# A change to a kernel

A Trainium2 kernel in Tile. Each change is traced through the code before it is run; then its result is given, and at the end why.

## The inputs

From the reference program:

~~~python
D_MODEL = 2048
BATCH = 1
SEQ = 256
DEPTH = 1
BRANCH_WIDTH = 1024
N_BRANCH = 3
DIL_PAIRS = ((128, 1), (512, 4), (2048, 16))
N_DIL_GROUPS = 3
A_HEADS = 8
A_HEAD_DIM = 128
HY_BANDS = 16
HY_EMB_DIM = 1 + 2 * HY_BANDS
HY_FFN = 64
HY_ORDER = 2
HY_SHORT = 3
HY_TARGET = 1e-2
HY_FAST_PCT = 0.3
HY_SLOW_PCT = 1.5
C_HEADS = 8
C_QK_DIM = 64
C_V_DIM = 128
Q_BLOCK = 128
N_BUCKETS = 32
REL_MAX_DIST = 1024
N_BIAS_HEADS = N_DIL_GROUPS * A_HEADS + C_HEADS
NORM_EPS = 1e-6
NEG = -1e30
A_QKV_COLS = N_DIL_GROUPS * 3 * A_HEADS * A_HEAD_DIM
B_IN_COLS = (HY_ORDER + 1) * BRANCH_WIDTH
C_QKV_COLS = 2 * 2 * C_HEADS * C_QK_DIM + C_HEADS * C_V_DIM
MERGE_COLS = N_BRANCH * D_MODEL
COL_SIZES = (A_QKV_COLS, BRANCH_WIDTH, B_IN_COLS, BRANCH_WIDTH, C_QKV_COLS, BRANCH_WIDTH, MERGE_COLS)
IN_COLS = int(sum(COL_SIZES))
SPLITS = [int(s) for s in np.cumsum(COL_SIZES)[:-1]]
kernel_name = "hybrid_dilated_hyena_diffattn_encoder"
_drawn_inputs = setup_inputs
def setup_inputs(seed: int = 0) -> dict:
    key = jax.random.key(seed)
    ks = jax.random.split(key, 20)
    f32 = jnp.float32
    nrm = lambda k, shape, s: jax.random.normal(k, shape, f32) * s
    return {
        "x": nrm(ks[0], (BATCH, SEQ, D_MODEL), 1.0),
        "norm_g": 1.0 + nrm(ks[1], (DEPTH, D_MODEL), 0.02),
        "final_g": 1.0 + nrm(ks[2], (D_MODEL,), 0.02),
        "w_in": nrm(ks[3], (DEPTH, D_MODEL, IN_COLS), D_MODEL ** -0.5),
        "merge_b": nrm(ks[4], (DEPTH, N_BRANCH, D_MODEL), 0.02),
        "rel_bias": nrm(ks[5], (N_BUCKETS, N_BIAS_HEADS), 0.2),
        "hy_conv": nrm(ks[6], (DEPTH, HY_SHORT, B_IN_COLS), HY_SHORT ** -0.5),
        "hy_w1": nrm(ks[7], (DEPTH, HY_EMB_DIM, HY_FFN), HY_EMB_DIM ** -0.5),
        "hy_b1": nrm(ks[8], (DEPTH, HY_FFN), 0.1),
        "hy_freq": 1.0 + nrm(ks[9], (DEPTH, 2, HY_FFN), 0.05),
        "hy_w2": nrm(ks[10], (DEPTH, HY_FFN, HY_FFN), HY_FFN ** -0.5),
        "hy_b2": nrm(ks[11], (DEPTH, HY_FFN), 0.1),
        "hy_w3": nrm(ks[12], (DEPTH, HY_FFN, HY_ORDER * 2 * BRANCH_WIDTH), 0.05 * HY_FFN ** -0.5),
        "hy_skip": nrm(ks[13], (DEPTH, HY_ORDER, BRANCH_WIDTH), 0.5),
        "diff_lam": nrm(ks[14], (DEPTH, 4, C_QK_DIM), 0.1),
        "diff_g": 1.0 + nrm(ks[15], (DEPTH, C_V_DIM), 0.02),
        "w_proj": nrm(ks[16], (DEPTH, N_BRANCH, BRANCH_WIDTH, D_MODEL), BRANCH_WIDTH ** -0.5),
        "w_out": nrm(ks[17], (DEPTH, D_MODEL, D_MODEL), D_MODEL ** -0.5),
    }
def setup_inputs(seed=0):
    import zlib
    import numpy as np
    out = dict(_drawn_inputs(seed))
    spreads = {}
    factors = {'norm_g': 4.696,
     'final_g': 7.653,
     'merge_b': 8.0,
     'hy_b1': 8.0,
     'hy_freq': 8.0,
     'hy_b2': 8.0,
     'diff_g': 64.0,
     'rel_bias': 3.768}
    for name, (base, spread) in spreads.items():
        noise = np.random.default_rng([zlib.crc32(name.encode()), seed]).standard_normal(out[name].shape)
        drawn = base * np.exp(spread * noise) if base else spread * noise
        out[name] = __import__('jax').numpy.asarray(drawn.astype(out[name].dtype))
    for name, factor in factors.items():
        out[name] = (out[name] * factor).astype(out[name].dtype)
    return out
~~~

## The kernel

This version passes the check below. Parts that the changes do not touch are left out, as marked.

~~~python
import math
from contextlib import ExitStack
import numpy as np
import concourse.bass as bass
import concourse.tile as tile
from concourse import mybir
from concourse._compat import with_exitstack
F32 = mybir.dt.float32
F32R = mybir.dt.float32r
AF = mybir.ActivationFunctionType
OP = mybir.AluOpType
S = 256
D = 2048
KT = 16
BW = 1024
HEADS = 8
NEG = 1e30
EPS = 1e-6
PSUM = bass.MemoryType.PSUM
DRAM = bass.MemoryType.DRAM
TWO_PI = 2.0 * math.pi
MAGIC = 12582912.0
# ... lines 23 to 25 left out
PI_CLAMP = 3.1415925
def _plan():
    cols_a_gate, cols_b, cols_b_gate = 9216, 10240, 13312
    cols_c, cols_c_gate, cols_m = 14336, 17408, 18432
    units = []
    b = lambda kind, c, **k: units.append(dict(kind=kind, lay="b", c=c, **k))
    def a(kind, cols, n, src="w_in", **k):
        nk = 2048 // n
        for t in range(KT // nk):
            units.append(dict(kind=kind, lay="a", cols=cols, n=n, nk=nk, t=t, src=src,
                              last=(t == KT // nk - 1), **k))
    for br, c0 in ((0, cols_a_gate), (1, cols_b_gate)):
        for i in range(8):
            b("gate", c0 + 128 * i, br=br, i=i)
    for qd in range(4):
        for s in range(3):
            for ct in range(2):
                b("conv", cols_b + s * BW + qd * 256 + ct * 128, s=s, qd=qd, ct=ct)
        h0 = 2 * qd
        vc = lambda g, h: g * 3072 + 2048 + h * 128
        a("av", [vc(0, h0), vc(0, h0 + 1), vc(1, h0), vc(1, h0 + 1)], 512, pair=qd, off=0)
        a("av", [vc(2, h0), vc(2, h0 + 1)], 256, pair=qd, off=512)
        for h in (h0, h0 + 1):
            for g in range(3):
                for s in range(2):
                    b("aqk", g * 3072 + s * 1024 + h * 128, h=h, g=g, s=s)
    for i in range(8):
        b("gate", cols_c_gate + 128 * i, br=2, i=i)
    for half in range(2):
        a("cv", [cols_c + 2048 + (4 * half + j) * 128 for j in range(4)], 512, half=half)
        for h in range(4 * half, 4 * half + 4):
            for s in range(2):
                b("cqk", cols_c + s * 1024 + h * 128, h=h, s=s)
    for n in range(3):
        for dp in range(8):
            for j in range(2):
                b("merge", cols_m + n * D + (2 * dp + j) * 128, n=n, d=2 * dp + j)
            units.append(dict(kind="proj", lay="p", n=n, dp=dp))
    for ch in range(4):
        a("out", [ch * 512 + 128 * j for j in range(4)], 512, src="w_out", ch=ch)
    return units
UNITS = _plan()
NU = len(UNITS)
def _stream(w_in, w_proj, w_out):
    ws = np.empty((NU, 128, 2048), w_in.dtype)
    wi = w_in.reshape(KT, 128, -1)
    wo = w_out.reshape(KT, 128, -1)
    wp = w_proj.reshape(3, 8, 128, D)
    for i, u in enumerate(UNITS):
        if u["lay"] == "b":
            ws[i].reshape(128, KT, 128)[:] = wi[:, :, u["c"]:u["c"] + 128].transpose(1, 0, 2)
        elif u["lay"] == "a":
            src = wi if u["src"] == "w_in" else wo
            dst = ws[i].reshape(128, u["nk"], u["n"])
            for j, c in enumerate(u["cols"]):
                dst[:, :, 128 * j:128 * j + 128] = \
                    src[u["t"] * u["nk"]:(u["t"] + 1) * u["nk"], :, c:c + 128].transpose(1, 0, 2)
        else:
            dst = ws[i].reshape(128, 2, 8, 128)
            for j in range(2):
                c = (2 * u["dp"] + j) * 128
                dst[:, j] = wp[u["n"], :, :, c:c + 128].transpose(1, 0, 2)
    return ws
def _order():
    return np.concatenate([np.arange(0, S, 2), np.arange(1, S, 2)])
def _bucket(rel):
    rel = np.asarray(rel)
    nb, me = 16, 8
    n = np.abs(rel)
    nf = np.maximum(n, 1).astype(np.float64)
    large = me + np.floor(np.log(nf / me) / math.log(1024 / me) * (nb - me) + 1e-9).astype(np.int64)
    large = np.minimum(large, nb - 1)
    return (rel > 0) * nb + np.where(n < me, n, large)
def _constants():
    c = {}
    m = np.arange(256) - 127
    d = np.clip(np.concatenate([2 * m - 1, 2 * m, 2 * m + 1]), -255, 255)
    oh = np.zeros((35, 768), np.float32)
    oh[_bucket(d), np.arange(768)] = -1.0
    oh[32] = np.where(np.abs(d) <= 64, 0.0, NEG)
    oh[33] = np.where(d % 4 == 0, 0.0, NEG)
    oh[34] = np.where(d % 16 == 0, 0.0, NEG)
    c["onehot"] = oh
    ind = np.zeros((3, 32), np.float32)
    for g in range(3):
        ind[g, 8 * g:8 * g + 8] = 1.0
    c["tabl"] = ind
    i = np.arange(128)[:, None].astype(np.float64)
    w = 2 * np.pi * (np.arange(128)[None] + 0.5) / 512
# ... lines 115 to 117 left out
    L = S
# ... lines 119 to 125 left out
    c["decay"] = np.ascontiguousarray(
        decay.reshape(2, 128, 4, 256).transpose(2, 1, 0, 3)).astype(np.float32)
    c["ident"] = np.eye(128, dtype=np.float32)
    return c
@with_exitstack
def trunk_kernel(ctx: ExitStack, tc: tile.TileContext, A, out, dbg=None):
    nc = tc.nc
    ctx.enter_context(tc.manual_schedule())
    base = ctx.enter_context(tc.tile_pool(name="base", bufs=1))
    psum = ctx.enter_context(tc.tile_pool(name="psum", bufs=1, space=PSUM))
    dram = ctx.enter_context(tc.tile_pool(name="dram", bufs=1, space=DRAM))
    phase = {}
    raw, hl, acc_of = {}, {}, {}
    def load(i):
        if i < NU:
            raw[i] = base.tile([128, 2048], F32, name=f"raw{i}", tag="raw", bufs=3)
            n = 2 if i < 3 else 1
            for h in range(n):
                c = slice(2048 // n * h, 2048 // n * (h + 1))
                nc.sync.dma_start(raw[i][:, c], A["ws"][i][:, c])
    def split_half(i, h):
        if i >= NU:
            return
        t = base.tile([128, 2, 1024], F32R, name=f"hl{i}_{h}", tag="hl", bufs=4)
        hl[i, h] = t
        src = raw[i][:, 1024 * h:1024 * h + 1024]
        nc.scalar.copy(t[:, 0], src)
        nc.vector.tensor_tensor(t[:, 1], src, t[:, 0].bitcast(F32), op=OP.subtract)
    def k1(name):
        return base.tile([128, 256], F32, name=name, tag="k1", bufs=8)
    def slab(name, shape, dt=F32):
        return base.tile(shape, dt, name=name, tag="slab", bufs=14)
    def k4(name, shape, dt=F32):
        return phase["ab"].tile(shape, dt, name=name, tag="k4", bufs=6)
    ab_ctx = ExitStack()
    phase["ab"] = ab_ctx.enter_context(tc.tile_pool(name="ab", bufs=1))
    ones = base.tile([128, 128], F32, name="ones")
    nc.vector.memset(ones, 1.0)
    eps = base.tile([128, 1], F32, name="eps")
    nc.vector.memset(eps, EPS)
    warm = base.tile([128, 1], F32, name="warm")
    norm_g = base.tile([128, KT], F32, name="norm_g")
    nc.scalar.dma_start(norm_g, A["norm_g"])
    raw[0] = base.tile([128, 2048], F32, name="raw0", tag="raw", bufs=3)
    xt = []
    for c in range(4):
        t = k4(f"xt{c}", [128, 4, 256])
        nc.sync.dma_start(t, A["xT"][:, 4 * c:4 * c + 4, :])
        xt.append(t)
        if c in (0, 2):
            h = slice(512 * c, 512 * c + 1024)
            nc.sync.dma_start(raw[0][:, h], A["ws"][0][:, h])
    for i in (1, 2):
        load(i)
    nc.scalar.activation(warm, eps, AF.Sqrt)
    def const(name, shape, eng=None, tag=None):
        if tag:
            t = base.tile(shape, F32, name=name, tag="k1", bufs=8)
        else:
            t = base.tile(shape, F32, name=name)
        (eng or nc.gpsimd).dma_start(t, A[name])
        return t
    oh = slab("oh", [35, 768])
    nc.gpsimd.dma_start(oh, A["onehot"])
    tabl = const("tabl", [35, 32])
    wps = psum.tile([128, 128], F32, name="wps", tag="pa")
    def warm_up(n):
        for j in range(n):
            nc.tensor.matmul(wps, ones, ones, start=j == 0, stop=j == n - 1)
    warm_up(18)
    ps_strip = psum.tile([32, 2, 512], F32, name="ps_strip", tag="pb")
    for j in range(2):
        nc.tensor.matmul(ps_strip[:, j, 0:384], tabl, oh[:, 384 * j:384 * j + 384], start=True, stop=True)
    warm_up(4)
    sq = [k4(f"sq{j}", [128, 4, 256]) for j in range(2)]
    sq += [slab(f"sq{j}", [128, 4, 256]) for j in (2, 3)]
    for c in range(4):
        nc.gpsimd.tensor_tensor(sq[c], xt[c], xt[c], op=OP.mult)
    for c in (0, 2):
        nc.gpsimd.tensor_tensor(sq[c], sq[c], sq[c + 1], op=OP.add)
    w1 = const("w1", [33, 128], tag="k1")
    zT = const("zT", [33, 256], tag="k1")
    fparam = const("fparam", [128, 4])
    w2 = const("w2", [64, 128], tag="k1")
    dft = slab("dft", [128, 4, 128])
    nc.gpsimd.dma_start(dft, A["dft"])
    idft = const("idft", [128, 4, 128])
    ident = const("ident", [128, 128])
    convw = const("convw", [128, 24, 3])
    merge_b = const("merge_b", [128, 48])
    diff_g = const("diff_g", [128, 1])
    convraw = []
    for j in range(2):
        t = base.tile([128, 260], F32, name=f"convraw{j}")
        nc.vector.memset(t[:, 0:1], 0.0)
        nc.vector.memset(t[:, 258:260], 0.0)
        convraw.append(t)
    xg = []
    for c in range(4):
        for k in range(4):
            if k % 2 == 0:
                t = slab(f"xg{c}_{k}", [128, 2, 512], F32R)
                xg.append(t)
            g = norm_g[:, 4 * c + k:4 * c + k + 1]
            o = t[:, k % 2]
            nc.scalar.activation(o[:, 0:256], xt[c][:, k], AF.Copy, scale=g)
            nc.vector.scalar_tensor_tensor(o[:, 256:512], xt[c][:, k], g, o[:, 0:256].bitcast(F32),
                                           op0=OP.mult, op1=OP.subtract)
        if c % 2 == 0:
            split_half(0, c // 2)
    hT = base.tile([128, KT, 512], F32R, name="hT")
    rstd = base.tile([128, 256], F32, name="rstd")
    def stats_sum():
        for a, b in ((sq[0], sq[2]), (sq[0][:, 0:2], sq[0][:, 2:4]), (sq[0][:, 0], sq[0][:, 1])):
            nc.vector.tensor_tensor(a, a, b, op=OP.add)
        return sq[0][:, 0]
    def stats_rstd(tot):
        pst = psum.tile([128, 256], F32, name="pst", tag="pa")
        nc.tensor.matmul(pst, ones, tot, start=True, stop=True)
        std = k1("std")
        nc.scalar.activation(std, pst, AF.Sqrt, scale=1.0 / D, bias=eps)
        nc.vector.reciprocal(rstd, std)
    def t_norm():
        t = {}
        for c in range(10):
            if c >= 2:
                j = c - 2
                hi, lo = hT[:, 2 * j:2 * j + 2, 0:256], hT[:, 2 * j:2 * j + 2, 256:512]
                nc.vector.tensor_tensor(lo, t[j], hi.bitcast(F32), op=OP.subtract)
            if 1 <= c < 9:
                j = c - 1
                nc.scalar.copy(hT[:, 2 * j:2 * j + 2, 0:256], t[j])
            if c < 8:
                t[c] = k4(f"hf{c}", [128, 2, 256])
                for k in range(2):
                    nc.vector.scalar_tensor_tensor(t[c][:, k], xt[c // 2][:, 2 * (c % 2) + k],
                                                   norm_g[:, 2 * c + k:2 * c + k + 1], rstd,
                                                   op0=OP.mult, op1=OP.mult)
            yield
    strips = dram.tile([32, 3, 256], F32, name="strips")
    def t_strips():
        st = k4("strip_sb", [32, 2, 384])
        nc.scalar.copy(st, ps_strip[:, :, 0:384])
        nc.gpsimd.dma_start(strips.rearrange("h s m -> h (s m)"), st.rearrange("h a m -> h (a m)"))
        yield
    hidHL = base.tile([128, 256], F32R, name="hidHL")
    dftHL = base.tile([128, 2, 4, 128], F32R, name="dftHL")
    idftHL = base.tile([128, 2, 4, 128], F32R, name="idftHL")
    def sine(ps, j, name):
        arg = k1(name + "a")
        nc.vector.tensor_scalar(arg, ps, fparam[:, 2 * j:2 * j + 1], fparam[:, 2 * j + 1:2 * j + 2],
                                op0=OP.add, op1=OP.mult)
        kk = k1(name + "k")
        nc.vector.tensor_scalar(kk, arg, 1.0 / TWO_PI, MAGIC, op0=OP.mult, op1=OP.add)
        nc.vector.tensor_scalar(kk, kk, MAGIC, None, op0=OP.subtract)
        for cst in (_C1, _C2, _C3):
            nc.vector.scalar_tensor_tensor(arg, kk, -cst, arg, op0=OP.mult, op1=OP.add)
        nc.vector.tensor_scalar(arg, arg, PI_CLAMP, -PI_CLAMP, op0=OP.min, op1=OP.max)
        yield
        o = k1(name + "s")
        nc.scalar.activation(o, arg, AF.Sin)
        return o
    def t_hidden():
        ps = psum.tile([128, 256], F32, name="ps_h1", tag="pb")
        nc.tensor.matmul(ps, w1, zT, start=True, stop=True)
        h1 = yield from sine(ps, 0, "h1")
        yield
        ps = psum.tile([128, 256], F32, name="ps_h2", tag="pb")
        nc.tensor.matmul(ps, w2, h1[0:64], start=True, stop=True)
        h2 = yield from sine(ps, 1, "h2")
        nc.scalar.copy(hidHL, h2)
        nc.vector.tensor_tensor(hidHL[64:128], h2[64:128], hidHL[64:128].bitcast(F32), op=OP.subtract)
        yield
        nc.scalar.copy(dftHL[:, 0], dft)
        nc.vector.tensor_tensor(dftHL[:, 1], dft, dftHL[:, 0].bitcast(F32), op=OP.subtract)
        nc.scalar.copy(idftHL[:, 0], idft)
        nc.vector.tensor_tensor(idftHL[:, 1], idft, idftHL[:, 0].bitcast(F32), op=OP.subtract)
        yield
    def mm3(o, lh, ll, rh, rl, start, stop):
        nc.tensor.matmul(o, lh, rh, start=start, stop=False)
        nc.tensor.matmul(o, lh, rl, start=False, stop=False)
        nc.tensor.matmul(o, ll, rh, start=False, stop=stop)
    def split2(x, nm):
        hi = slab(nm + "hi", [128, 2, 2, 256], F32R)
        lo = slab(nm + "lo", [128, 2, 2, 256], F32R)
        nc.scalar.copy(hi, x)
        nc.vector.tensor_tensor(lo, x, hi.bitcast(F32), op=OP.subtract)
        return hi, lo
    def forward(xh, xl, zname):
        ps = psum.tile([128, 2, 2, 256], F32, name="ps_f" + zname, tag="pb")
        for par in range(2):
            for f in range(2):
                mm3(ps[:, par, f], dftHL[:, 0, 2 * par + f], dftHL[:, 1, 2 * par + f],
                    xh(par, f), xl(par, f), True, True)
        ev = phase["ab"].tile([128, 2, 256], F32, name="ev" + zname, tag="ev", bufs=1)
        nc.scalar.copy(ev, ps[:, 0])
        z = k4(zname, [128, 2, 2, 256])
        nc.vector.tensor_tensor(z[:, :, 0], ev, ps[:, 1], op=OP.add)
        nc.vector.tensor_tensor(z[:, :, 1], ev, ps[:, 1], op=OP.subtract)
        return z
    decay = {}
    G = {}
    def filt_load(qd, o):
        w3 = k4(f"w3_{qd}_{o}", [128, 2, 256])
        nc.gpsimd.dma_start(w3, A["w3"][qd, o])
        sk = k1(f"sk{qd}_{o}")
        nc.gpsimd.dma_start(sk[0:1], A["skip"][o:o + 1, 256 * qd:256 * qd + 256])
        if o == 0:
            dc = phase["ab"].tile([128, 2, 256], F32, name=f"dc{qd}", tag="dc", bufs=1)
            nc.gpsimd.dma_start(dc, A["decay"][qd])
            decay[qd] = dc
        return w3, sk
    def t_filter(qd, o):
# ... lines 339 to 348 left out
        ps = psum.tile([128, 2, 2, 256], F32, name=f"ps_ef{qd}_{o}", tag="pb")
# ... lines 350 to 362 left out
    U = {}
    def spectra(z, g, nm):
        p1 = z
        p2 = k4("p2" + nm, [128, 2, 2, 256])
        nc.vector.tensor_tensor(p2, z, g[:, ::-1], op=OP.mult)
        nc.vector.tensor_tensor(p1, z, g, op=OP.mult)
        yield
        nc.vector.tensor_tensor(p1[:, 0], p1[:, 0], p1[:, 1], op=OP.subtract)
        nc.vector.tensor_tensor(p1[:, 1], p2[:, 0], p2[:, 1], op=OP.add)
        nc.vector.tensor_tensor(p2[:, 0], p1[:, :, 0], p1[:, :, 1], op=OP.add)
        nc.vector.tensor_tensor(p2[:, 1], p1[:, :, 0], p1[:, :, 1], op=OP.subtract)
        yield
        return p2
    def t_hyena(qd):
        yield
        ps = psum.tile([128, 2, 2, 256], F32, name=f"ps_t{qd}", tag="pb")
# ... lines 379 to 386 left out
        x1 = phase["ab"].tile([128, 2, 256], F32, name=f"x1_{qd}", tag="x1", bufs=1)
# ... lines 388 to 394 left out
        ps = psum.tile([128, 2, 256], F32, name=f"ps_i{qd}", tag="pb")
# ... lines 396 to 409 left out
        ps = psum.tile([128, 2, 256], F32, name=f"ps_o{qd}", tag="pb")
# ... lines 411 to 419 left out
    QK, V = {}, {}
# ... lines 421 to 423 left out
    ABIAS = {}
    def load_abias(h):
        t = phase["ab"].tile([128, 6, 128], F32, name=f"ab{h}", tag="ab", bufs=2)
        nc.gpsimd.dma_start(t[:, 0:3], toeplitz(h, 0, 3))
        nc.gpsimd.dma_start(t[:, 3:5], toeplitz(8 + h, 1, 2, 8 * 768))
        ABIAS[h] = t
    def t_attn_a(h):
# ... lines 431 to 433 left out
        lg = psum.tile([128, 2, 512], F32, name=f"lg{h}", tag="pa")
# ... lines 435 to 439 left out
        P = k4(f"P{h}", [128, 2, 512])
        mx = base.tile([128, 2], F32, name=f"mx{h}", tag="mx", bufs=2)
        sm = base.tile([128, 2], F32, name=f"sm{h}", tag="sm", bufs=2)
# ... lines 443 to 454 left out
        rc = base.tile([128, 2], F32, name=f"rc{h}", tag="rc", bufs=2)
# ... lines 456 to 461 left out
        pt = psum.tile([128, 8, 128], F32, name=f"pt{h}", tag="pa")
# ... lines 463 to 475 left out
        av = psum.tile([128, 2, 128], F32, name=f"av{h}", tag="pa")
# ... lines 477 to 486 left out
    CBIAS = {}
    def load_cbias(h):
        t = phase["c"].tile([128, 3, 128], F32, name=f"cb{h}", tag="cb", bufs=2)
        nc.gpsimd.dma_start(t, toeplitz(24 + h, 0, 3))
        CBIAS[h] = t
    nlam = base.tile([128, 1], F32, name="nlam")
    def lam_init():
# ... lines 494 to 500 left out
        e = base.tile([128, 2], F32, name="lam_e")
# ... lines 502 to 505 left out
    def t_attn_c(h):
        qk, v, cb = QK["c", h], V["c", h // 4], CBIAS[h]
        v0 = 128 * (h % 4)
        lg = psum.tile([128, 2, 2, 256], F32, name=f"clg{h}", tag="pa")
# ... lines 510 to 514 left out
        P = phase["c"].tile([128, 2, 2, 256], F32, name=f"cP{h}", tag="cP", bufs=1)
        mx = base.tile([128, 4], F32, name=f"cmx{h}", tag="cmx", bufs=2)
        sm = base.tile([128, 4], F32, name=f"csm{h}", tag="csm", bufs=2)
# ... lines 518 to 526 left out
        rc = base.tile([128, 2, 2], F32, name=f"crc{h}", tag="crc", bufs=2)
        nc.vector.reciprocal(rc, sm.rearrange("p (a b) -> p a b", a=2))
        nc.vector.tensor_tensor(rc[:, :, 1], rc[:, :, 1], nlam.to_broadcast([128, 2]), op=OP.mult)
        for qt in range(2):
            nc.vector.tensor_scalar(P[:, qt, 0], P[:, qt, 0], rc[:, qt, 0:1], None, op0=OP.mult)
            nc.vector.scalar_tensor_tensor(P[:, qt, 0], P[:, qt, 1], rc[:, qt, 1:2], P[:, qt, 0],
                                           op0=OP.mult, op1=OP.add)
        if h + 2 < HEADS:
            load_cbias(h + 2)
        yield "late"
        pt = psum.tile([128, 2, 256], F32, name=f"cpt{h}", tag="pa")
        for kt in range(2):
            for qt in range(2):
                nc.tensor.transpose(pt[:, kt, 128 * qt:128 * qt + 128],
                                    P[:, qt, 0, 128 * kt:128 * kt + 128], ident)
        PT = phase["c"].tile([128, 2, 2, 256], F32R, name=f"cPT{h}", tag="cPT", bufs=1)
        nc.scalar.copy(PT[:, 0], pt)
        nc.vector.tensor_tensor(PT[:, 1], pt, PT[:, 0].bitcast(F32), op=OP.subtract)
        yield "late"
        av = psum.tile([128, 2, 128], F32, name=f"cav{h}", tag="pa")
# ... lines 547 to 552 left out
    CO = {}
    def t_cnorm():
        co = CO["o"]
        ms = base.tile([128, 16], F32, name="ms")
        ps = psum.tile([128, 16], F32, name="ps_ms", tag="pb")
        prev = None
        for hp in range(5):
            if prev is not None:
                for j in range(4):
                    c = 4 * (hp - 1) + j
                    nc.tensor.matmul(ps[:, c:c + 1], prev[:, j // 2, 128 * (j % 2):128 * (j % 2) + 128],
                                     ones[:, 0:1], start=True, stop=True)
            if hp < 4:
                prev = phase["c"].tile([128, 2, 256], F32, name=f"csq{hp}", tag="qkc", bufs=3)
                nc.scalar.activation(prev, co[:, 2 * hp:2 * hp + 2], AF.Square)
                yield
        nc.scalar.activation(ms, ps, AF.Sqrt, scale=1.0 / 128, bias=eps)
        nc.vector.reciprocal(ms, ms)
        nc.vector.tensor_scalar(ms, ms, 1.0 - (0.8 - 0.6 * math.exp(0.0)), None, op0=OP.mult)
        yield
        for j in range(2):
            pb = psum.tile([128, 8, 128], F32, name=f"ps_bc{j}", tag="pb")
            for c in range(8):
                cc = 8 * j + c
                nc.tensor.transpose(pb[:, c], ms[:, cc:cc + 1].to_broadcast([128, 128]), ident)
            b = br[2][j].rearrange("p h i -> p (h i)")
            cj = co[:, 4 * j:4 * j + 4].rearrange("p h i -> p (h i)")
# ... lines 580 to 582 left out
    BHL = {}
    def t_bsplit(n, alloc):
        tiles = []
        for j in range(4):
            t = alloc(f"bhl{n}_{j}", [128, 2, 512], F32R)
            src = br[n][j // 2][:, 2 * (j % 2):2 * (j % 2) + 2]
            nc.scalar.copy(t[:, :, 0:256], src)
            nc.vector.tensor_tensor(t[:, :, 256:512], src, t[:, :, 0:256].bitcast(F32), op=OP.subtract)
            tiles.append(t)
            BHL[n] = tiles
            yield
    def slab2(name, shape, dt=F32):
        return phase["n"].tile(shape, dt, name=name, tag="slab2", bufs=6)
    br = [[], [], []]
    y = []
    yHL = []
    sg = {}
    xres = []
    fin = {}
    acc_a = {}
    def new_acc(i, j=0):
        t = psum.tile([128, 512], F32, name=f"acc{i}_{j}", tag="acc", bufs=4)
        return t
    def mm_unit(i, h, ms=(0, 1)):
        u = UNITS[i]
        t = hl[i, h]
        if u["lay"] in "bp":
            if u["lay"] == "p":
                acc = acc_of[i, h] = new_acc(i, h)
                ks, first, last = range(8), True, True
            else:
                if h == 0:
                    acc_of[i] = new_acc(i)
                acc = acc_of[i]
                ks, first, last = range(8 * h, 8 * h + 8), h == 0, h == 1
            for j, kt in enumerate(ks):
                if u["lay"] == "p":
                    m = BHL[u["n"]][kt // 2][:, kt % 2]
                elif i < i_conv:
                    m = xg[kt // 2][:, kt % 2]
                else:
                    m = hT[:, kt]
                nc.tensor.matmul(acc, t[:, 0, 128 * j:128 * j + 128], m,
                                 start=first and j == 0, stop=False)
                nc.tensor.matmul(acc[:, 0:256], t[:, 1, 128 * j:128 * j + 128], m[:, 0:256],
                                 start=False, stop=last and j == 7)
        else:
            n, nk = u["n"], u["nk"]
            if u["t"] == 0 and h == 0 and 0 in ms:
                acc_a["cur"] = [new_acc(i, m) for m in range(2)]
            acc = acc_a["cur"]
            for j in range(nk // 2):
                kt = u["t"] * nk + h * (nk // 2) + j
                src = yHL[kt // 2][:, kt % 2] if u["kind"] == "out" else hT[:, kt]
                wh, wl = t[:, 0, n * j:n * j + n], t[:, 1, n * j:n * j + n]
                for m in ms:
                    xh, xl = src[:, 128 * m:128 * m + 128], src[:, 256 + 128 * m:384 + 128 * m]
                    o = acc[m][:, 0:n]
                    nc.tensor.matmul(o, xh, wh, start=kt == 0, stop=False)
                    nc.tensor.matmul(o, xh, wl, start=False, stop=False)
                    nc.tensor.matmul(o, xl, wh, start=False, stop=kt == KT - 1)
            acc_of[i] = acc
    def half_b(acc, nm, scale=1.0):
        t = base.tile([128, 256], F32, name="eb" + nm, tag="eb", bufs=2)
        if scale == 1.0:
            nc.scalar.copy(t, acc[:, 256:512])
        else:
            nc.scalar.mul(t, acc[:, 256:512], scale)
        return t
    def summed(acc, nm, dst, scale=1.0):
        eb = half_b(acc, nm, scale)
        if scale == 1.0:
            nc.vector.tensor_tensor(dst, acc[:, 0:256], eb, op=OP.add)
        else:
            nc.vector.scalar_tensor_tensor(dst, acc[:, 0:256], scale, eb, op0=OP.mult, op1=OP.add)
    tasks = {"a": [], "b": []}
    queued = []
    place = {"a": None, "b": None}
    def ev_gate(i, u):
        if u["i"] % 4 == 0:
            br[u["br"]].append(slab(f"br{u['br']}_{u['i']}", [128, 4, 256]))
        d = br[u["br"]][u["i"] // 4][:, u["i"] % 4]
        summed(acc_of[i], f"{i}", d)
        if i < i_conv:
            nc.vector.tensor_tensor(d, d, rstd, op=OP.mult)
        yield
        nc.scalar.activation(d, d, AF.Silu)
    def ev_conv(i, u):
        eb = half_b(acc_of[i], f"{i}")
        cr = convraw[i % 2]
        ct = u["s"] * 8 + u["qd"] * 2 + u["ct"]
        v129 = cr[:, 1:259].rearrange("p (a b) -> p a b", a=2)[:, ::-1, 0:128]
        v130 = cr.rearrange("p (a b) -> p a b", a=2)
        p2 = lambda x: x.rearrange("p (a b) -> p a b", a=2)
        nc.vector.tensor_tensor(v129, p2(acc_of[i][:, 0:256]), p2(eb), op=OP.add)
        yield
        uu = k1(f"u{i}")
        nc.scalar.activation(p2(uu), v129, AF.Copy, scale=convw[:, ct, 1:2])
        yield
        nc.vector.scalar_tensor_tensor(p2(uu), v130[:, :, 0:128], convw[:, ct, 0:1], p2(uu),
                                       op0=OP.mult, op1=OP.add)
        nc.vector.scalar_tensor_tensor(p2(uu), v130[:, :, 1:129], convw[:, ct, 2:3], p2(uu),
                                       op0=OP.mult, op1=OP.add)
# ... lines 686 to 696 left out
        acc = acc_of[i]
# ... lines 698 to 711 left out
    def ev_aqk(i, u):
# ... lines 713 to 726 left out
        if g == 2 and sd == 1:
            tasks["a"].append(t_attn_a(h))
    def put_q(i, d, scale):
        rev = lambda x: x.rearrange("p (a i) -> p a i", a=2)[:, :, ::-1]
        p2 = lambda x: x.rearrange("p (a i) -> p a i", a=2)
        eb = half_b(acc_of[i], f"{i}", scale)
        nc.vector.scalar_tensor_tensor(rev(d), p2(acc_of[i][:, 0:256]), scale, p2(eb),
                                       op0=OP.mult, op1=OP.add)
    def ev_cv(i, u):
        if not u["last"]:
            return
        vh, vl = V["c", u["half"]] = [slab(f"cv{u['half']}_{j}", [128, 2, 512], F32R) for j in range(2)]
        acc = acc_of[i]
        for m in range(2):
            nc.scalar.copy(vh[:, m], acc[m])
            nc.vector.tensor_tensor(vl[:, m], acc[m], vh[:, m].bitcast(F32), op=OP.subtract)
            yield
    def ev_cqk(i, u):
# ... lines 745 to 747 left out
        if u["s"] == 0:
            qk = QK["c", h] = phase["c"].tile([128, 6, 256], F32R, name=f"qkc{h}", tag="qkc", bufs=3)
# ... lines 750 to 772 left out
    def ev_merge(i, u):
        sg[u["n"], u["d"]] = k1(f"mg{i}")
        summed(acc_of[i], f"{i}", sg[u["n"], u["d"]])
        yield
        if u["n"]:
            sigmoid(u["n"], u["d"])
    def sigmoid(n, d):
        nc.scalar.activation(sg[n, d], sg[n, d], AF.Sigmoid, bias=merge_b[:, 16 * n + d:16 * n + d + 1])
    def ev_proj(i, u):
# ... lines 782 to 787 left out
        for j in range(2):
# ... lines 789 to 797 left out
            if n == 2:
# ... lines 799 to 801 left out
                nc.scalar.copy(o[:, 0:256], yd)
                nc.vector.tensor_tensor(o[:, 256:512], yd, o[:, 0:256].bitcast(F32), op=OP.subtract)
            yield
    def add_out(i, ch, m):
        c = 512 * (ch % 2)
        x = xres[m][ch // 2][:, c:c + 512]
        nc.vector.tensor_tensor(x, acc_of[i][m], x, op=OP.add)
        nc.scalar.activation(fin["sq"], x, AF.Square, accum_out=fin["ss"][m][:, ch:ch + 1])
        nc.vector.tensor_tensor(x, x, fin["g"][ch // 2][:, c:c + 512], op=OP.mult)
    def ev_out(i, u):
        if not u["last"]:
            return
        for m in range(2):
            add_out(i, u["ch"], m)
            yield
    EV = dict(gate=ev_gate, conv=ev_conv, av=ev_av, aqk=ev_aqk, cv=ev_cv, cqk=ev_cqk,
              merge=ev_merge, proj=ev_proj, out=ev_out)
    def step(q):
        while tasks[q]:
            try:
                place[q] = next(tasks[q][0])
                return
            except StopIteration:
                tasks[q].pop(0)
        place[q] = None
    def drain(q):
        while tasks[q]:
            step(q)
    tasks["b"] += [t_strips(), t_norm(), t_hidden(), t_filter(0, 0)]
    first = {}
    for i, u in enumerate(UNITS):
        first.setdefault((u["kind"], u.get("br"), u.get("n") if u["kind"] in ("merge",) else None), i)
    i_conv = first["conv", None, None]
    i_cgate = first["gate", 2, None]
# ... lines 836 to 839 left out
    for i in range(NU):
# ... lines 841 to 843 left out
        if i == i_c:
# ... lines 845 to 847 left out
            phase["c"] = c_ctx.enter_context(tc.tile_pool(name="c", bufs=1))
            CO["o"] = phase["c"].tile([128, 8, 256], F32, name="co")
            for h in range(2):
                load_cbias(h)
            lam_init()
            tasks["b"].append(t_bsplit(0, slab))
        if i == i_n[0] + 18:
            drain("a")
            c_ctx.close()
            phase["n"] = n_ctx.enter_context(tc.tile_pool(name="n", bufs=1))
            tasks["b"].append(t_bsplit(1, slab2))
        if i == i_n[1] + 10:
            tasks["b"].append(t_bsplit(2, slab))
        if i == i_out:
            for m in range(2):
                xres.append([])
                for j in range(2):
                    t = slab2(f"xres{m}_{j}", [128, 1024])
                    nc.gpsimd.dma_start(t, A["x"][m][:, 1024 * j:1024 * j + 1024])
                    xres[m].append(t)
                fin.setdefault("ss", []).append(base.tile([128, 4], F32, name=f"ss{m}"))
            fin["g"] = []
            for j in range(2):
                t = slab(f"fing{j}", [128, 1024])
                nc.gpsimd.dma_start(t, bass.AP(tensor=A["final_g"].tensor,
                                               offset=A["final_g"].offset + 1024 * j,
                                               ap=[[0, 128], [1, 1024]]))
                fin["g"].append(t)
            fin["sq"] = phase["n"].tile([128, 512], F32, name="fsq")
            nc.scalar.activation(fin["sq"][:, 0:1], eps, AF.Sqrt)
        if i < 3:
            evs = []
        elif i < 5:
            evs = [2 * (i - 3), 2 * (i - 3) + 1]
        else:
            evs = [i - 1]
        evs = [EV[UNITS[e]["kind"]](e, UNITS[e]) for e in evs]
        for e in evs:
            next(e, None)
        split_half(i + 1, 0)
        for e in evs:
            next(e, None)
        split_half(i + 1, 1)
        for e in evs:
            for _ in e:
                pass
        load(i + 3)
        if i >= NU - 2:
            continue
        mm_unit(i, 0)
        if i == 2:
            stats_rstd(total_sq)
        late = [q for q in "ab" if place[q] == "late"]
        if i > 2:
            for q in "ab":
                if q not in late:
                    step(q)
        mm_unit(i, 1)
        for q in late:
            step(q)
        for q, t in queued:
            tasks[q].append(t)
        del queued[:]
        if i == 1:
            total_sq = stats_sum()
    for m in range(2):
        st = base.tile([128, 4], F32, name=f"st{m}")
        nc.vector.tensor_reduce(st[:, 0:1], fin["ss"][m][:, 0:3], axis=mybir.AxisListType.X, op=OP.add)
        nc.vector.tensor_scalar(st[:, 0:1], st[:, 0:1], 1.0 / D, EPS, op0=OP.mult, op1=OP.add)
        for i in (NU - 2, NU - 1):
            for h in range(2):
                mm_unit(i, h, (m,))
        o0, o1 = xres[m]
        for j in range(2):
            c = slice(512 + 256 * j, 768 + 256 * j)
            nc.vector.tensor_tensor(o1[:, c], acc_of[NU - 1][m][:, 256 * j:256 * j + 256], o1[:, c], op=OP.add)
        nc.scalar.activation(fin["sq"][:, 0:256], o1[:, 512:768], AF.Square, accum_out=st[:, 1:2])
        nc.vector.scalar_tensor_tensor(fin["sq"][:, 256:512], o1[:, 768:1024], 1.0, o1[:, 768:1024],
                                       op0=OP.mult, op1=OP.mult, accum_out=st[:, 2:3])
        nc.vector.tensor_tensor(st[:, 3:4], st[:, 1:2], st[:, 2:3], op=OP.add)
        nc.scalar.activation(st[:, 3:4], st[:, 3:4], AF.Sqrt, scale=1.0 / D, bias=st[:, 0:1])
        rs = st[:, 3:4]
        nc.vector.reciprocal(rs, rs)
        nc.scalar.activation(o0[:, 0:512], o0[:, 0:512], AF.Copy, scale=rs)
        nc.scalar.activation(o0[:, 512:896], o0[:, 512:896], AF.Copy, scale=rs)
        nc.vector.tensor_scalar(o1[:, 0:512], o1[:, 0:512], rs, None, op0=OP.mult)
        nc.sync.dma_start(out[m][:, 1024:1536], o1[:, 0:512])
        nc.vector.tensor_scalar(o0[:, 896:1024], o0[:, 896:1024], rs, None, op0=OP.mult)
        nc.vector.scalar_tensor_tensor(o1[:, 512:1024], o1[:, 512:1024], rs, fin["g"][1][:, 512:1024],
                                       op0=OP.mult, op1=OP.mult)
        nc.scalar.dma_start(out[m][:, 0:512], o0[:, 0:512])
        nc.sync.dma_start(out[m][:, 512:1024], o0[:, 512:1024])
        nc.scalar.dma_start(out[m][:, 1536:2048], o1[:, 512:1024])
    n_ctx.close()
def _arrays(x, norm_g, final_g, w_in, merge_b, rel_bias, hy_conv, hy_w1, hy_b1, hy_freq, hy_w2, hy_b2,
            hy_w3, hy_skip, diff_lam, diff_g, w_proj, w_out):
    a = _constants()
    pi = _order()
    x2 = x[0]
    a["ws"] = _stream(w_in[0], w_proj[0], w_out[0])
    a["xT"] = x2[pi].T.reshape(KT, 128, S).transpose(1, 0, 2)
    a["x"] = x2[pi].reshape(2, 128, D)
    a["norm_g"] = norm_g[0].reshape(KT, 128).T
    a["final_g"] = final_g
    a["merge_b"] = merge_b[0].reshape(48, 128).T
    a["tabl"] = np.concatenate([rel_bias, a["tabl"]], 0)
    a["convw"] = hy_conv[0].reshape(3, 24, 128).transpose(2, 1, 0)
    a["w1"] = np.concatenate([hy_w1[0]] * 2, 1)
    a["w2"] = np.concatenate([hy_w2[0]] * 2, 1)
    fp = np.stack([hy_b1[0], hy_freq[0, 0], hy_b2[0], hy_freq[0, 1]], 1)
    a["fparam"] = np.concatenate([fp, fp], 0)
    w3 = hy_w3[0].reshape(64, 2, 2, 4, 256).transpose(3, 1, 0, 2, 4)
    a["w3"] = np.concatenate([w3, w3], 2)
    a["skip"] = hy_skip[0]
    a["lamp"] = diff_lam[0]
    a["diff_g"] = diff_g[0].reshape(128, 1)
    return {k: np.ascontiguousarray(v) for k, v in a.items()}
def kernel(**inputs):
    import concourse.bacc as bacc
    from concourse.bass_utils import run_bass_kernel_spmd
    arrays = _arrays(**{k: np.asarray(v) for k, v in inputs.items()})
    nc = bacc.Bacc("TRN2", target_bir_lowering=False, num_devices=1)
    aps, feed = {}, {}
    for k, v in arrays.items():
        aps[k] = nc.dram_tensor(f"in_{k}", v.shape, mybir.dt.from_np(v.dtype), kind="ExternalInput").ap()
        feed[f"in_{k}"] = v
    o = nc.dram_tensor("out_0", (S, D), F32, kind="ExternalOutput").ap()
# ... lines 975 to 977 left out
    r = run_bass_kernel_spmd(nc, [feed], core_ids=[0])
    return r.results[0]["out_0"].reshape(1, S, D)
~~~

## The check

Each version is built for the chip and then run in the instruction-level simulator with its race detector on. The run must end, and the outputs must be finite and agree with the reference within bounds. A version can fail by a data race, a semaphore race, a deadlock, NaN or inf, wrong values, a read of memory that it has not written, or a refusal by the build. The simulator fills memory that was never written with NaN and refuses most reads of bytes that still belong to an earlier tile. Tile gives a tile its slot at its first write; tiles of one tag take their slots in the order in which the code first writes them, while other ready work may be reordered; a deadlock over slots is found when the kernel is built.

## Change 1, to the kernel above

~~~diff
--- before.py
+++ after.py
@@ -66,12 +66,20 @@
     return units
 UNITS = _plan()
 NU = len(UNITS)
+NS = 4
 def _stream(w_in, w_proj, w_out):
     ws = np.empty((NU, 128, 2048), w_in.dtype)
     wi = w_in.reshape(KT, 128, -1)
     wo = w_out.reshape(KT, 128, -1)
     wp = w_proj.reshape(3, 8, 128, D)
+    for q in range(NS):
+        dst = ws[q].reshape(128, NS, 4, 128)
+        for j in range(NS):
+            c = UNITS[j]["c"]
+            dst[:, j] = wi[4 * q:4 * q + 4, :, c:c + 128].transpose(1, 0, 2)
     for i, u in enumerate(UNITS):
+        if i < NS:
+            continue
         if u["lay"] == "b":
             ws[i].reshape(128, KT, 128)[:] = wi[:, :, u["c"]:u["c"] + 128].transpose(1, 0, 2)
         elif u["lay"] == "a":
@@ -139,18 +147,20 @@
     def load(i):
         if i < NU:
             raw[i] = base.tile([128, 2048], F32, name=f"raw{i}", tag="raw", bufs=3)
-            n = 2 if i < 3 else 1
+            n = 2 if i < NS else 1
             for h in range(n):
                 c = slice(2048 // n * h, 2048 // n * (h + 1))
                 nc.sync.dma_start(raw[i][:, c], A["ws"][i][:, c])
-    def split_half(i, h):
-        if i >= NU:
-            return
-        t = base.tile([128, 2, 1024], F32R, name=f"hl{i}_{h}", tag="hl", bufs=4)
-        hl[i, h] = t
-        src = raw[i][:, 1024 * h:1024 * h + 1024]
+    def split_part(i, h, c):
+        if (i, h) not in hl:
+            hl[i, h] = base.tile([128, 2, 1024], F32R, name=f"hl{i}_{h}", tag="hl", bufs=4)
+        t = hl[i, h][:, :, c]
+        src = raw[i][:, 1024 * h:1024 * h + 1024][:, c]
         nc.scalar.copy(t[:, 0], src)
         nc.vector.tensor_tensor(t[:, 1], src, t[:, 0].bitcast(F32), op=OP.subtract)
+    def split_half(i, h):
+        if i < NU:
+            split_part(i, h, slice(0, 1024))
     def k1(name):
         return base.tile([128, 256], F32, name=name, tag="k1", bufs=8)
     def slab(name, shape, dt=F32):
@@ -165,18 +175,20 @@
     nc.vector.memset(eps, EPS)
     warm = base.tile([128, 1], F32, name="warm")
     norm_g = base.tile([128, KT], F32, name="norm_g")
-    nc.scalar.dma_start(norm_g, A["norm_g"])
+    nc.sync.dma_start(norm_g, A["norm_g"])
     raw[0] = base.tile([128, 2048], F32, name="raw0", tag="raw", bufs=3)
-    xt = []
-    for c in range(4):
-        t = k4(f"xt{c}", [128, 4, 256])
-        nc.sync.dma_start(t, A["xT"][:, 4 * c:4 * c + 4, :])
-        xt.append(t)
-        if c in (0, 2):
-            h = slice(512 * c, 512 * c + 1024)
-            nc.sync.dma_start(raw[0][:, h], A["ws"][0][:, h])
+    xt = [k4(f"xt{c}", [128, 4, 256]) for c in range(4)]
+    def load_x(c, k0=0, k1=4):
+        nc.sync.dma_start(xt[c][:, k0:k1], A["xT"][:, 4 * c + k0:4 * c + k1, :])
+    for j in range(2):
+        load_x(0, 2 * j, 2 * j + 2)
+        c = slice(512 * j, 512 * j + 512)
+        nc.sync.dma_start(raw[0][:, c], A["ws"][0][:, c])
+    nc.sync.dma_start(raw[0][:, 1024:2048], A["ws"][0][:, 1024:2048])
     for i in (1, 2):
+        load_x(i)
         load(i)
+    load_x(3)
     nc.scalar.activation(warm, eps, AF.Sqrt)
     def const(name, shape, eng=None, tag=None):
         if tag:
@@ -185,24 +197,18 @@
             t = base.tile(shape, F32, name=name)
         (eng or nc.gpsimd).dma_start(t, A[name])
         return t
+    ident = const("ident", [128, 128])
     oh = slab("oh", [35, 768])
     nc.gpsimd.dma_start(oh, A["onehot"])
     tabl = const("tabl", [35, 32])
     wps = psum.tile([128, 128], F32, name="wps", tag="pa")
-    def warm_up(n):
-        for j in range(n):
-            nc.tensor.matmul(wps, ones, ones, start=j == 0, stop=j == n - 1)
-    warm_up(18)
+    for j in range(16):
+        nc.tensor.matmul(wps, ones, ones, start=j == 0, stop=j == 15)
     ps_strip = psum.tile([32, 2, 512], F32, name="ps_strip", tag="pb")
-    for j in range(2):
-        nc.tensor.matmul(ps_strip[:, j, 0:384], tabl, oh[:, 384 * j:384 * j + 384], start=True, stop=True)
-    warm_up(4)
-    sq = [k4(f"sq{j}", [128, 4, 256]) for j in range(2)]
-    sq += [slab(f"sq{j}", [128, 4, 256]) for j in (2, 3)]
-    for c in range(4):
-        nc.gpsimd.tensor_tensor(sq[c], xt[c], xt[c], op=OP.mult)
-    for c in (0, 2):
-        nc.gpsimd.tensor_tensor(sq[c], sq[c], sq[c + 1], op=OP.add)
+    def strip_products():
+        for j in range(2):
+            nc.tensor.matmul(ps_strip[:, j, 0:384], tabl, oh[:, 384 * j:384 * j + 384],
+                             start=True, stop=True)
     w1 = const("w1", [33, 128], tag="k1")
     zT = const("zT", [33, 256], tag="k1")
     fparam = const("fparam", [128, 4])
@@ -210,7 +216,6 @@
     dft = slab("dft", [128, 4, 128])
     nc.gpsimd.dma_start(dft, A["dft"])
     idft = const("idft", [128, 4, 128])
-    ident = const("ident", [128, 128])
     convw = const("convw", [128, 24, 3])
     merge_b = const("merge_b", [128, 48])
     diff_g = const("diff_g", [128, 1])
@@ -220,28 +225,35 @@
         nc.vector.memset(t[:, 0:1], 0.0)
         nc.vector.memset(t[:, 258:260], 0.0)
         convraw.append(t)
-    xg = []
-    for c in range(4):
-        for k in range(4):
-            if k % 2 == 0:
-                t = slab(f"xg{c}_{k}", [128, 2, 512], F32R)
-                xg.append(t)
-            g = norm_g[:, 4 * c + k:4 * c + k + 1]
-            o = t[:, k % 2]
-            nc.scalar.activation(o[:, 0:256], xt[c][:, k], AF.Copy, scale=g)
-            nc.vector.scalar_tensor_tensor(o[:, 256:512], xt[c][:, k], g, o[:, 0:256].bitcast(F32),
-                                           op0=OP.mult, op1=OP.subtract)
-        if c % 2 == 0:
-            split_half(0, c // 2)
+    xg = [slab(f"xg{j}", [128, 2, 512], F32R) for j in range(8)]
+    def split_x(k):
+        g = norm_g[:, k:k + 1]
+        o = xg[k // 2][:, k % 2]
+        x = xt[k // 4][:, k % 4]
+        nc.scalar.activation(o[:, 0:256], x, AF.Copy, scale=g)
+        nc.vector.scalar_tensor_tensor(o[:, 256:512], x, g, o[:, 0:256].bitcast(F32),
+                                       op0=OP.mult, op1=OP.subtract)
+    split_x(0)
+    split_part(0, 0, slice(0, 512))
+    for k in (1, 2, 3):
+        split_x(k)
+    split_part(0, 0, slice(512, 1024))
+    split_half(0, 1)
     hT = base.tile([128, KT, 512], F32R, name="hT")
     rstd = base.tile([128, 256], F32, name="rstd")
-    def stats_sum():
-        for a, b in ((sq[0], sq[2]), (sq[0][:, 0:2], sq[0][:, 2:4]), (sq[0][:, 0], sq[0][:, 1])):
-            nc.vector.tensor_tensor(a, a, b, op=OP.add)
-        return sq[0][:, 0]
-    def stats_rstd(tot):
+    sq = base.tile([128, 2, 2], F32, name="sq")
+    tok = {}
+    def stats_load(j):
+        tok[j] = k4(f"tok{j}", [128, 1024])
+        nc.sync.dma_start(tok[j], A["x"][j // 2][:, 1024 * (j % 2):1024 * (j % 2) + 1024])
+    def stats_square(j):
+        nc.scalar.activation(tok[j], tok[j], AF.Square, accum_out=sq[:, j // 2, j % 2:j % 2 + 1])
+    def stats_rstd():
+        tot = base.tile([128, 2], F32, name="tot")
+        nc.vector.tensor_tensor(tot, sq[:, :, 0], sq[:, :, 1], op=OP.add)
         pst = psum.tile([128, 256], F32, name="pst", tag="pa")
-        nc.tensor.matmul(pst, ones, tot, start=True, stop=True)
+        for m in range(2):
+            nc.tensor.transpose(pst[:, 128 * m:128 * m + 128], tot[:, m:m + 1].to_broadcast([128, 128]), ident)
         std = k1("std")
         nc.scalar.activation(std, pst, AF.Sqrt, scale=1.0 / D, bias=eps)
         nc.vector.reciprocal(rstd, std)
@@ -606,7 +618,18 @@
     def mm_unit(i, h, ms=(0, 1)):
         u = UNITS[i]
         t = hl[i, h]
-        if u["lay"] in "bp":
+        if i < NS:
+            for j in (2 * h, 2 * h + 1):
+                if i == 0:
+                    acc_of[j] = new_acc(j)
+                acc = acc_of[j]
+                for k in range(4):
+                    c = slice(512 * (j % 2) + 128 * k, 512 * (j % 2) + 128 * k + 128)
+                    m = xg[2 * i + k // 2][:, k % 2]
+                    nc.tensor.matmul(acc, t[:, 0, c], m, start=i == 0 and k == 0, stop=False)
+                    nc.tensor.matmul(acc[:, 0:256], t[:, 1, c], m[:, 0:256],
+                                     start=False, stop=i == NS - 1 and k == 3)
+        elif u["lay"] in "bp":
             if u["lay"] == "p":
                 acc = acc_of[i, h] = new_acc(i, h)
                 ks, first, last = range(8), True, True
@@ -875,15 +898,20 @@
                 fin["g"].append(t)
             fin["sq"] = phase["n"].tile([128, 512], F32, name="fsq")
             nc.scalar.activation(fin["sq"][:, 0:1], eps, AF.Sqrt)
-        if i < 3:
+        if i < NS:
             evs = []
-        elif i < 5:
-            evs = [2 * (i - 3), 2 * (i - 3) + 1]
+        elif i == NS:
+            evs = [0, 1]
+        elif i == NS + 1:
+            evs = [2, 3, 4]
         else:
             evs = [i - 1]
         evs = [EV[UNITS[e]["kind"]](e, UNITS[e]) for e in evs]
         for e in evs:
             next(e, None)
+        if i < NS - 1:
+            for k in range(4 * i + 4, 4 * i + 8):
+                split_x(k)
         split_half(i + 1, 0)
         for e in evs:
             next(e, None)
@@ -892,13 +920,19 @@
             for _ in e:
                 pass
         load(i + 3)
+        if i in (0, 1):
+            stats_load(2 * i)
+            stats_load(2 * i + 1)
+        if i in (2, 3):
+            stats_square(2 * i - 4)
+            stats_square(2 * i - 3)
         if i >= NU - 2:
             continue
         mm_unit(i, 0)
-        if i == 2:
-            stats_rstd(total_sq)
+        if i == 1:
+            strip_products()
         late = [q for q in "ab" if place[q] == "late"]
-        if i > 2:
+        if i > NS - 1:
             for q in "ab":
                 if q not in late:
                     step(q)
@@ -908,8 +942,8 @@
         for q, t in queued:
             tasks[q].append(t)
         del queued[:]
-        if i == 1:
-            total_sq = stats_sum()
+        if i == NS - 1:
+            stats_rstd()
     for m in range(2):
         st = base.tile([128, 4], F32, name=f"st{m}")
         nc.vector.tensor_reduce(st[:, 0:1], fin["ss"][m][:, 0:3], axis=mybir.AxisListType.X, op=OP.add)
~~~

### Trace

1. Hunks in order.
- `NS = 4`; `_stream` repacks ws[0..3]: ws[q] holds K tiles 4q..4q+3 for the first four gate column blocks.
- `load` halves the DMA for i < 4. `split_part` is a column-sliced split on tag "hl".
- `norm_g` moves to the sync queue. The x and raw0 loads are reordered into pieces (tags "k4", "raw").
- `ident` is loaded first on gpsimd. The warm-up is 16 matmuls on `wps`. `strip_products` is deferred (`ps_strip`, tag "pb"). The old gpsimd `sq` tiles (two k4, two slab) are gone.
- The eight `xg` slabs are handled by `split_x`.
- New `sq` [128,2,2], `tok` (four k4 tiles) and `tot` [128,2]. `stats_rstd` uses two transposes into `pst` (tag "pa").
- `mm_unit` gets an i < 4 branch over four acc banks.
- The loop gets new `evs`, `split_x`, stats calls, a `strip_products` call, tasks stepped from i = 4, and `stats_rstd` at i = 3.

2. Host layout. `dst = ws[q].reshape(128, NS, 4, 128)` puts block j, tile k at column 512j+128k. The source `wi[4q:4q+4, :, c:c+128].transpose(1,0,2)` is (128,4,128), matching `dst[:, j]`. UNITS[0..3] are gates of branch 0 and carry "c". The kernel reads half h = j//2 at `512 * (j % 2) + 128 * k`. For j = 3, k = 2 that is 1024+768 = 1792, and the host gives 1536+256 = 1792. The moving operand `xg[2 * i + k // 2][:, k % 2]` is K tile 4i+k. The layouts agree.

3. Are all `xg` tiles written before use? K tiles 0..3 are split before the loop. At i = 0, k = 4..7; at i = 1, 8..11; at i = 2, 12..15. `mm_unit(i)` reads 4i..4i+3: unit 1 reads 4..7, written at i = 0, and unit 3 reads 12..15, written at i = 2. `norm_g` and `xt` are written by DMAs earlier in code. Every read has a writer.

4. Does `split_part` recreate a tile? `(0, 0)` is created on the first call and filled on 0:512, then reused on 512:1024. `split_half(0, 1)` covers the other tile. Hi and lo of all 1024 columns are written. raw0 is loaded as 0:512, 512:1024, 1024:2048, which is complete. For hl with four slots, hl[2,*] at i = 1 wants hl[0,*], last read by `mm_unit(0)` at i = 0; hl[3,*] at i = 2 wants hl[1,*], read at i = 1.

5. PSUM groups. At i = 0, h = 0 opens acc 0 and 1, and h = 1 opens acc 2 and 3. Each is [128,512] F32 = 2048 B, one bank. `start=i == 0 and k == 0` fires once per bank and covers all 512 columns. Four groups are open together; the Trainium skill's PSUM page says a `first_mm` clears bits over its own bank and written quadrants only, so distinct banks keep the partial sums. The last matmul at i = 3, k = 3 has stop. `wps`, `pst` and `ps_strip` use other tags.

6. Evacuation and acc slots. Tag "acc" has four slots. i = 4: evs [0, 1] read acc0 and acc1 before `mm_unit(4)` takes one. i = 5: evs [2, 3, 4] run, and `mm_unit(5)` takes a freed bank. i = 6: evs [5]. No unit is skipped or repeated. br[0] gains a slab at unit 0 and another at unit 4; 2 and 3 index `br[0][0]`. "eb" has two slots with three gates, but each eb is read in the same `summed` call that writes it. `rstd` is written at the end of i = 3, before the first `d * rstd` at i = 4.

7. Statistics values. `tok[j]` is rows m = j//2, columns 1024(j%2) onward of `A["x"]`, and squares go to `sq[:, m, j%2]`. i = 2 squares 0 and 1; i = 3 squares 2 and 3. All four columns exist before `tot`. Transposing broadcast `tot[:, m]` gives pst[p, 128m+i] = tot[i, m] on every partition. Rows follow `x2[pi]`, the same order as the columns of `xT`. `scale=1.0 / D` and `eps` are kept. `ident` is loaded earlier by gpsimd. Both transposes are F32 into PSUM, disjoint columns, nothing accumulated.

8. k4 slots: six. xt0..3 hold four until `t_norm`; tok0 and tok1 take the rest at i = 0. `stats_load(2)` stands at i = 1, while `stats_square(0)` stands at i = 2. Is there a cycle? The tok2 DMA on sync waits for the tok0 square on ACT. Before that square ACT needs xt3 and raw2, raw3. The sync order is ..., xt3, load(3), tok0, tok1, load(4), tok2, tok3, load(5). All of those are ahead of tok2. hl[3,*] needs PE's `mm_unit(1)`, whose inputs are also ahead. tok3 waits likewise for the tok1 square. Then load(5) follows, first needed for split_half(5) at i = 4. No edge returns to tok2.

9. Could tok2 be tied to xt0's slot, whose last read needs `rstd` and so tok2? Slots come from a free pool. The earlier code supports this: after xt0..3, sq0, sq1, a fixed rotation would tie `strip_sb` to xt0, although `t_norm` follows it on queue b, and hf0 to xt1 before its last read. So tok2 takes the slot the square releases. What remains is whether `manual_schedule` lets ACT pass a sync DMA that waits for a slot; under the stated rule other ready work may proceed.

10. Slab slots: oh, dft, eight xg make ten of 14, and br0 adds two; two earlier sq slabs are gone. oh is released after `strip_products` at i = 1. `ps_strip` is then read by `t_strips` at i = 4, and ps_h1 on "pb" comes later. k1 still has w1, zT, w2, std. Base grows by tens of bytes.

11. Queue b starts one trip later. `t_strips` at i = 4, `t_norm` c = 0..9 at i = 5..14, `t_hidden` from i = 15. `i_conv` is 16, so `hT` is complete two trips before its first read. Later deadlines of queue b depend on lines left out (ev_conv, t_filter, t_hyena, the loop's head); no claim is made on them.

12. Operand legality: the Square ACTIVATE is in place with a [128,1] accumulator output, as `add_out` has it on SBUF; the [128,2] add reads step-2 SBUF columns on VectorE. GpSimd now runs no elementwise work on `xt`. The removed gpsimd squares leave no reader of the old tiles, since `stats_sum` and `total_sq` are gone too.

13. Weighing: layout, accumulation, evacuation order and statistics all close. The riskiest new access is the first write of tok2 with six k4 tiles live; it closes by `stats_square(0)`, which depends on nothing queued behind it on sync. The small residue is strict builder ordering and the one-trip shift. The forecast is that the version should pass.

Verdict before the run: it passes the check (chance of passing: 77 in 100).

### Result

The version passed the check. It also gave the right result on a Trainium2 chip.

## Why change 1 passed

A near version read memory that it had not written, or went out of bounds:

~~~text
RuntimeError: Attempt to read data for sbuf tensor rstd_168 (id: 42) accessed memory that's uninitialized
~~~

From that version to this one:

~~~diff
--- before.py
+++ after.py
@@ -929,6 +929,4 @@
         if i >= NU - 2:
             continue
-        if i == NS:
-            stats_rstd()
         mm_unit(i, 0)
         if i == 1:
@@ -945,4 +943,6 @@
             tasks[q].append(t)
         del queued[:]
+        if i == NS - 1:
+            stats_rstd()
     for m in range(2):
         st = base.tile([128, 4], F32, name=f"st{m}")
~~~

Spreading the matmuls of the first four gates over trips 0 to 3 puts the first evacuation, that of gates 0 and 1, at trip `NS` = 4. There `evs = [0, 1]` runs ahead of `mm_unit(i, 0)`, and the first `next(e, None)` on each gate executes `nc.vector.tensor_tensor(d, d, rstd, op=OP.mult)`. The only writer of `rstd` is `nc.vector.reciprocal(rstd, std)` inside `stats_rstd()`. This version calls it under `if i == NS - 1:`, at the end of trip 3. By then the squares of trips 2 and 3 have filled all four columns of `sq`, and the write precedes the gates' reads in code order.

The near version called it under `if i == NS:`, just before `mm_unit(i, 0)`. That is still trip 4, but after the loops over `evs`. Gates 0 and 1 therefore read `rstd` before any instruction had written it, and Tile cannot derive a dependency on a write that comes later in the code. The message names exactly that tensor: `sbuf tensor rstd_168`, `uninitialized`.

The deciding rule is that a read must follow its writer in code order. The order comes from the code, and the refusal of unwritten bytes from the message. This version also gave the right result on the chip; no chip run of the near version is shown.

The trace in hindsight. The forecast was right. Step 6 decided it: "`rstd` is written at the end of i = 3, before the first `d * rstd` at i = 4". Step 13 ranked tok2 as the riskiest access; the near run shows that the place of the `rstd` write was a live risk too.

Step 12 is false in "in place with a [128,1] accumulator output, as `add_out` has it": `add_out` reads `x` and writes `fin["sq"]`, so it is not in place.

Step 9 rested on an inference about slot allocation, and step 11 left the later deadlines to omitted lines. The pass settles both for this build: no deadlock over k4 arose, and the one-trip shift did no harm.

To carry over. When a change moves the consumers of a computed statistic to other loop trips, list inside the trip where they first run whether the producer's call stands before or after the loop that evacuates them. The same trip number is not enough.
